# A change to a kernel

A Trainium2 kernel in Tile for eight cores. Each change is traced through the code before it is run; then its result is given, and at the end why.

## The inputs

From the reference program:

~~~python
D_MODEL = 1024
BATCH = 1
SEQ = 256
DEPTH = 2
CHUNK = 64
N_MIXERS = 2
LRU_WIDTH = D_MODEL
LRU_BLOCKS = 8
LRU_BLOCK = LRU_WIDTH // LRU_BLOCKS
CONV_WIDTH = 4
LRU_C = 8.0
FOX_HEADS = 16
FOX_HEAD_DIM = D_MODEL // FOX_HEADS
Q_BLOCK = 2 * CHUNK
D_FF = 7 * D_MODEL // 2
N_EXPERTS = 8
TOP_K = 2
RMS_EPS = 1e-6
N_LRU = (DEPTH + 1) // 2
N_FOX = DEPTH // 2
N_DENSE = (DEPTH + 1) // 2
N_MOE = DEPTH // 2
kernel_name = "hybrid_rglru_fox_moe_trunk"
_drawn_inputs = setup_float32
def setup_float32(seed: int = 0) -> dict:
    key = jax.random.key(0)
    ks = jax.random.split(key, 24)
    f32 = jnp.float32
    nrm = lambda k, shape, s: jax.random.normal(k, shape, f32) * s
    D = D_MODEL
    u = jax.random.uniform(ks[8], (N_LRU, LRU_WIDTH), f32, minval=0.9, maxval=0.999)
    a0 = u ** (1.0 / LRU_C)
    log_lambda = jnp.log(a0) - jnp.log1p(-a0)
    return {
        "x": nrm(ks[0], (BATCH, SEQ, D), 1.0),
        "norm_mix": 1.0 + nrm(ks[1], (DEPTH, D), 0.01),
        "norm_ffn": 1.0 + nrm(ks[2], (DEPTH, D), 0.01),
        "lru_w_in": nrm(ks[3], (N_LRU, D, 2 * LRU_WIDTH), D ** -0.5),
        "lru_conv_w": nrm(ks[4], (N_LRU, CONV_WIDTH, LRU_WIDTH), CONV_WIDTH ** -0.5),
        "lru_conv_b": nrm(ks[5], (N_LRU, LRU_WIDTH), 0.01),
        "lru_w_a": nrm(ks[6], (N_LRU, LRU_BLOCKS, LRU_BLOCK, LRU_BLOCK), LRU_BLOCK ** -0.5),
        "lru_b_a": nrm(ks[7], (N_LRU, LRU_WIDTH), 0.01),
        "lru_w_x": nrm(ks[9], (N_LRU, LRU_BLOCKS, LRU_BLOCK, LRU_BLOCK), LRU_BLOCK ** -0.5),
        "lru_b_x": nrm(ks[10], (N_LRU, LRU_WIDTH), 0.01),
        "lru_log_lambda": log_lambda,
        "lru_w_out": nrm(ks[11], (N_LRU, LRU_WIDTH, D), LRU_WIDTH ** -0.5),
        "fox_w_in": nrm(ks[12], (N_FOX, D, 4 * D + FOX_HEADS), D ** -0.5),
        "fox_b_f": jax.random.uniform(ks[13], (N_FOX, FOX_HEADS), f32, minval=1.0, maxval=6.0),
        "fox_q_gain": 1.0 + nrm(ks[14], (N_FOX, FOX_HEAD_DIM), 0.01),
        "fox_k_gain": 1.0 + nrm(ks[15], (N_FOX, FOX_HEAD_DIM), 0.01),
        "fox_w_out": nrm(ks[16], (N_FOX, D, D), D ** -0.5),
        "ffn_w_gate": nrm(ks[17], (N_DENSE, D, D_FF), D ** -0.5),
        "ffn_w_up": nrm(ks[18], (N_DENSE, D, D_FF), D ** -0.5),
        "ffn_w_down": nrm(ks[19], (N_DENSE, D_FF, D), D_FF ** -0.5),
        "moe_router": nrm(ks[20], (N_MOE, D, N_EXPERTS), D ** -0.5),
        "moe_w_gate": nrm(ks[21], (N_MOE, N_EXPERTS, D, D_FF), D ** -0.5),
        "moe_w_up": nrm(ks[22], (N_MOE, N_EXPERTS, D, D_FF), D ** -0.5),
        "moe_w_down": nrm(ks[23], (N_MOE, N_EXPERTS, D_FF, D), D_FF ** -0.5),
    }
def setup_float32(seed=0):
    import zlib
    import numpy as np
    out = dict(_drawn_inputs(seed))
    spreads = {}
    factors = {'lru_b_a': 8.0, 'lru_b_x': 4.031, 'fox_q_gain': 4.012, 'fox_k_gain': 4.042}
    for name, (base, spread) in spreads.items():
        noise = np.random.default_rng([zlib.crc32(name.encode()), seed]).standard_normal(out[name].shape)
        drawn = base * np.exp(spread * noise) if base else spread * noise
        out[name] = __import__('jax').numpy.asarray(drawn.astype(out[name].dtype))
    for name, factor in factors.items():
        out[name] = (out[name] * factor).astype(out[name].dtype)
    return out
def setup_inputs():
    return {k: jnp.asarray(v).astype(jnp.bfloat16) for k, v in setup_float32(0).items()}
~~~

## The kernel

This version passes the check below. Parts that the changes do not touch are left out, as marked.

~~~python
from concourse import mybir
from concourse.masks import make_identity
import concourse.bass as bass
BF = mybir.dt.bfloat16
F32 = mybir.dt.float32
HF = mybir.dt.float16
ACTF = mybir.ActivationFunctionType
ALU = mybir.AluOpType
AX = mybir.AxisListType
ALLC = ("core_a", "core_b", "hbm")
G = [list(range(8))]
EPS = 1e-6
NEG = -1.0e30
def input_shard_spec():
    return {
# ... lines 16 to 21 left out
        "lru_b_x": (None, ALLC),
        "lru_log_lambda": (None, ALLC),
        "lru_w_out": (None, None, ALLC),
        "fox_w_out": (None, None, ALLC),
# ... lines 26 to 31 stand in the diff
    }
def kernel(tc, ins, outs):
    nc = tc.nc
    S, D, FF, E = 256, 1024, 448, 8
    FT, FP = 4, 112
    bulk_dmas = []
    def bulk(out, in_, depth=2):
        i = nc.sync.dma_start(out=out, in_=in_)
        if len(bulk_dmas) >= depth:
            tc.add_manual_dep(i.ins, bulk_dmas[-depth].ins.name,
                              mybir.DependencyInfo(mybir.DependencyClass.Sync, mybir.DependencyReason.DATA),
# ... lines 43 to 58 stand in the diff
                n = mybir.dt.size(dt)
                for d in shape[1:]:
                    n *= d
                if n <= 512 or name.endswith("_r") or name == "x0s":
                    return ap0.tile(shape, dt, name=name, tag=tag or name)
                if n <= 1056:
                    return p1k.tile(shape, dt, name=name, tag="t1k")
                if n <= 2048:
                    return p2k.tile(shape, dt, name=name, tag="t2k")
                return p4k.tile(shape, dt, name=name, tag="t4k")
        def bank(name, dt=F32, n=512):
            return pp.tile([128, n], dt, name=name, tag="b")
# ... lines 71 to 77 stand in the diff
        q.dma_start(out=prm[16:18, :], in_=ins["norm_ffn"][:, :])
        nc.sync.dma_start(out=prm[18:19, :], in_=ins["norm_mix"][1:2, bass.ds(pid * 128, 128)])
        q.dma_start(out=prm[32:36, :], in_=ins["lru_conv_w"][0])
        for r, nm in ((36, "lru_conv_b"), (37, "lru_b_a"), (38, "lru_b_x"), (39, "lru_log_lambda")):
            q.dma_start(out=prm[r : r + 1, :], in_=ins[nm][:, :])
        for r, nm in ((40, "fox_q_gain"), (41, "fox_k_gain")):
# ... lines 84 to 92 left out
        q.dma_start(out=w_a[:, 1, :], in_=ins["lru_w_x"][0, 0])
        xs = ap.tile([128, 2, 128], BF, name="xs")
        nc.sync.dma_start(out=xs[:], in_=ins["x"][0][:, bass.ds(pid * 128, 128)].rearrange("(n p) d -> p n d", p=128))
        bf2 = cp.tile([128, 2], BF, name="bf2")
# ... lines 97 to 109 stand in the diff
        wqkg = wp.tile([128, 8, 3, 128], BF, name="wqkg")
        wvf = wp.tile([128, 8, 130], BF, name="wvf")
        fw = ins["fox_w_in"][0]
        for j, blk in ((0, 0), (1, 1), (2, 3)):
            bulk(wqkg[:, :, j, :], fw[:, bass.ds(pid * 128 + blk * D, 128)].rearrange("(k p) c -> p k c", p=128))
        bulk(wvf[:, :, 0:128], fw[:, bass.ds(pid * 128 + 2 * D, 128)].rearrange("(k p) c -> p k c", p=128))
# ... lines 116 to 140 stand in the diff
        nc.vector.tensor_copy(pv[:], pps[:, 0:48])
        g_ffn0, g_ffn1, g_mix1 = pv[:, 16:17], pv[:, 17:18], pv[:, 18:19]
        sp = cp.tile([128, 8], F32, name="sp")
# ... lines 144 to 151 stand in the diff
        psp4 = cp.tile([128, 1], F32, name="psp4")
        nc.vector.tensor_scalar(psp4[:], sp[:, 5:6], 4.0, None, ALU.mult)
        hb = cp.tile([128, 2], F32, name="hb")
        nc.vector.tensor_scalar(hb[:], pv[:, 37:39], 0.5, None, ALU.mult)
        qg = cp.tile([128, 1], F32, name="qg")
        nc.vector.tensor_scalar(qg[:], pv[:, 40:41], 0.125, None, ALU.mult)
        def allgather(name, mine, small=None):
            every = ap.tile([128, 8, S], mine.dtype, name=name)
            shared = [every[:]]
            if small is not None:
                sev = ap.tile([128, 8, 2], F32, name=name + "_ss")
                shared.append(sev[:])
            with tc.collective(replica_groups=G, shared_outs=shared, sems=len(shared)) as cc:
                inc = cc.remote_dma_broadcast_einops(every[:], mine, remote_sem=cc.sems[0], repeat="R p f -> S p R f")
                if small is not None:
                    inc2 = cc.remote_dma_broadcast_einops(sev[:], small, remote_sem=cc.sems[1], repeat="R p f -> S p R f")
                cc.wait_inc(cc.sems[0], inc, acquire=[every[:]])
                if small is not None:
                    cc.wait_inc(cc.sems[1], inc2, acquire=[sev[:]])
            if small is None:
                return every
            return every, sev
        epst = cp.tile([128, 1], F32, name="epst")
        nc.vector.memset(epst[:], EPS)
        two = cp.tile([128, 1], F32, name="two")
        nc.vector.memset(two[:], 2.0)
        def rsqrt(out, in_, name):
# ... lines 179 to 193 stand in the diff
            o = ap.tile([128, 2], F32, name=name + "_lso")
            nc.vector.tensor_copy(o[:], ps[:, 0:2])
            return o
# ... lines 197 to 204 stand in the diff
            for n in range(2):
                nc.tensor.matmul(ps[:, n * 128 : n * 128 + 128], lhsT=rb[:, n], rhs=identf[:], start=True, stop=True)
            rs = ap.tile([128, S], F32, name=name + "_rs")
            nc.scalar.copy(rs[:], ps[:, 0:S])
            return rs, rt
        def norms_all(sev, name):
            ss = ap.tile([128, 2], F32, name=name + "_sst")
            nc.vector.tensor_reduce(ss[:], sev[:].rearrange("p r n -> p n r"), AX.X, ALU.add)
            return norms(ss[:], name)
        def finish(name, ps, resid, g):
            xr = ap.tile([128, S], F32, name=name + "_r")
# ... lines 216 to 220 left out
        for hk in range(2):
            tp = bank("tp", BF, 1024)
# ... lines 223 to 226 left out
            src = tp[:].rearrange("p (k t) -> p k t", k=4)
            for kk in range(4):
                k = hk * 4 + kk
                if hk == 0:
                    nc.vector.tensor_scalar(xT[:, k], src[:, kk], pv[:, k : k + 1], None, ALU.mult)
                else:
                    nc.scalar.mul(xT[:, k], src[:, kk], pv[:, k : k + 1])
# ... lines 234 to 240 stand in the diff
        x0s = ap.tile([128, S], F32, name="x0s")
        nc.vector.tensor_copy(x0s[:], tps[:, 0:S])
        yx = bank("yx")
# ... lines 244 to 246 left out
        rs0, _ = norms(ss0[:], "n0")
        xpad = ap.tile([128, S + 4], F32, name="xpad")
        nc.vector.memset(xpad[:, 0:4], 0.0)
        nc.vector.tensor_tensor(xpad[:, 4:], yx[:, S:], rs0[:], ALU.mult)
# ... lines 251 to 257 stand in the diff
            nc.vector.scalar_tensor_tensor(xc[:], xpad[:, 1 + j : 1 + j + S], pv[:, 32 + j : 33 + j], xc[:], ALU.mult, ALU.add)
        xcb = ap.tile([128, S], HF, name="xcb")
        nc.vector.tensor_copy(xcb[:], xc[:])
        gp = bank("gp")
        for j in range(2):
# ... lines 263 to 284 stand in the diff
        nc.vector.tensor_tensor_scan(hs[:], aa[:], bb[:], 0.0, ALU.mult, ALU.add)
        g1 = ap.tile([128, S], HF, name="g1")
        nc.vector.tensor_tensor(g1[:], hs[:], gy[:], ALU.mult)
        g1a = allgather("g1a", g1[:])
        def out_proj(name, w, acts, resid, g):
            ps = bank(name + "_ps")
            for k in range(8):
                nc.tensor.matmul(ps[:, 0:S], lhsT=w[:, k, :], rhs=acts[:, k], start=(k == 0), stop=(k == 7))
            return finish(name, ps[:, 0:S], resid, g)
# ... lines 294 to 296 left out
        for hj in range(2):
            gpt, upt = bank("fg"), bank("fu")
# ... lines 299 to 306 left out
            if hj == 0:
                rs1, _ = norms_all(x1e, "n1")
        af = ap.tile([FP, FT, S], HF, name="af")
        rs1b = rs1[0:FP].unsqueeze(1).broadcast_to([FP, 2, S])
        for hj in range(2):
# ... lines 312 to 318 stand in the diff
        def rs_partials(name, banks, resid, g):
            snd = ap.tile([128, 8, S], HF, name=name + "_snd")
            for i, b in enumerate(banks):
                dst = snd[:, 2 * i : 2 * i + 2].rearrange("p a t -> p (a t)")
                if i % 2 == 0:
                    nc.vector.tensor_copy(dst, b[:])
                else:
                    nc.scalar.copy(dst, b[:])
            rcv = ap.tile([128, 8, S], HF, name=name + "_rcv")
            with tc.collective(replica_groups=G, shared_outs=[rcv[:]], sems=1) as cc:
                (r,) = cc.sems
                inc = cc.remote_dma_broadcast_einops(rcv[:], snd[:], remote_sem=r, rearrange="R p S f -> S p R f")
                cc.wait_inc(r, inc, acquire=[rcv[:]])
            ps = bank(name + "_sum")
            for k in range(8):
                nc.tensor.matmul(ps[:, 0:S], lhsT=ident[:], rhs=rcv[:, k], start=(k == 0), stop=(k == 7))
            if g is None:
                xn = ap.tile([128, S], BF, name=name + "_b")
                nc.vector.tensor_tensor(xn[:], ps[:, 0:S], resid[:], ALU.add)
                return xn
            return finish(name, ps[:, 0:S], resid, g)
        dbanks = []
        for i in range(4):
            b = bank("fd")
            for a in range(2):
                dt = 2 * i + a
                for j in range(FT):
# ... lines 346 to 351 stand in the diff
        for j in range(2):
            for k in range(8):
                nc.tensor.matmul(qk[:, j * S : j * S + S], lhsT=wqkg[:, k, j, :], rhs=x2a[:, k], start=(k == 0), stop=(k == 7))
        rs2, rt = norms_all(x2e, "n2")
# ... lines 356 to 363 left out
        for n in range(2):
            nc.vector.scalar_tensor_tensor(fz[:, n], vf[:, n * S + 128 : n * S + 130], rt[:, n : n + 1], bf2[:], ALU.mult, ALU.add)
        fa = ap.tile([128, 4], F32, name="fa")
# ... lines 367 to 375 stand in the diff
        nc.vector.tensor_copy(lhi[:], lf[:])
        llo = ap.tile([128, 4], BF, name="llo")
        nc.vector.tensor_tensor(llo[:], lf[:], lhi[:], ALU.subtract)
# ... lines 379 to 384 stand in the diff
        nc.vector.tensor_tensor(qk2[:], qks[:], qks[:], ALU.mult)
        qss = bank("qss")
        nc.tensor.matmul(qss[:], lhsT=bones[:], rhs=qk2[:].rearrange("p j t -> p (j t)"), start=True, stop=True)
# ... lines 388 to 398 left out
        for n in range(2):
            for h in range(2):
                nc.vector.tensor_scalar(vz[:, n, h, h * 64 : h * 64 + 64], vf[:, n * S + h * 64 : n * S + h * 64 + 64], rt[:, n : n + 1], None, ALU.mult)
        gs = ap.tile([128, S], F32, name="gs")
# ... lines 403 to 409 stand in the diff
        dg = ap.tile([128, 2, 2, 128], HF, name="dg")
        for qb in range(2):
            sc = bank("sc")
            nk = (qb + 1) * 128
            for h in range(2):
                o = sc[:, h * S : h * S + nk]
                nc.tensor.matmul(o, lhsT=qz[:, h, qb * 128 : qb * 128 + 128], rhs=kn[:, 0:nk], start=True, stop=False)
                for n in range(qb + 1):
                    for hl in range(2):
                        nc.tensor.matmul(o[:, n * 128 : nk], lhsT=lfb[:, hl, n * 2 + h, :], rhs=ucum[:, n, n * 128 : nk], start=False, stop=False)
                nc.tensor.matmul(o[:, qb * 128 : nk], lhsT=ident[:], rhs=cmask[:], start=False, stop=True)
# ... lines 421 to 427 stand in the diff
                nc.vector.tensor_scalar(dg[:, qb, h], ident[:], rsm[:, h : h + 1], None, ALU.mult)
        pT = ap.tile([128, 6, 128], HF, name="pT")
        ptp = [bank("ptp0"), bank("ptp1")]
        slots = [(0, 0, 0), (0, 1, 0), (1, 0, 0), (1, 0, 1), (1, 1, 0), (1, 1, 1)]
        for i, (qb, h, kb) in enumerate(slots):
# ... lines 433 to 438 left out
        for qb in range(2):
            mm = [(i, s) for i, s in enumerate(slots) if s[0] == qb]
            for c, (i, (_, h, kb)) in enumerate(mm):
                nc.tensor.matmul(oT[:, qb * 128 : qb * 128 + 128], lhsT=vz[:, kb, h, :], rhs=pT[:, i], start=(c == 0), stop=(c == len(mm) - 1))
        gsg = ap.tile([128, S], F32, name="gsg")
        nc.vector.tensor_scalar(gth[:], gth[:], 1.0, None, ALU.add)
        nc.vector.reciprocal(gsg[:], gth[:])
# ... lines 446 to 528 stand in the diff
~~~

## The check

Each version is built for the chip and then run in the instruction-level simulator with its race detector on. The run must end, and the outputs must be finite and agree with the reference within bounds. A version can fail by a data race, a semaphore race, a deadlock, NaN or inf, wrong values, a read of memory that it has not written, or a refusal by the build. The simulator fills memory that was never written with NaN and refuses most reads of bytes that still belong to an earlier tile. Tile gives a tile its slot at its first write; tiles of one tag take their slots in the order in which the code first writes them, while other ready work may be reordered; a deadlock over slots is found when the kernel is built.

## Change 1, to the kernel above

~~~diff
--- before.py
+++ after.py
@@ -26,6 +26,7 @@
         "ffn_w_gate": (None, None, ALLC),
         "ffn_w_up": (None, None, ALLC),
         "ffn_w_down": (None, ALLC, None),
+        "moe_router": (None, ALLC, None),
         "moe_w_gate": (None, None, None, ALLC),
         "moe_w_up": (None, None, None, ALLC),
         "moe_w_down": (None, None, ALLC, None),
@@ -43,16 +44,35 @@
                               reason="keep the DMA queue short")
         bulk_dmas.append(i)
         return i
+    from contextlib import ExitStack
+    early = ExitStack()
     with (
         tc.sbuf_pool(name="const", bufs=1) as cp,
-        tc.sbuf_pool(name="act", bufs=1) as ap0,
-        tc.sbuf_pool(name="t1k", bufs=14) as p1k,
-        tc.sbuf_pool(name="t2k", bufs=6) as p2k,
-        tc.sbuf_pool(name="t4k", bufs=8) as p4k,
-        tc.sbuf_pool(name="wts", bufs=1) as wp,
-        tc.sbuf_pool(name="moew", bufs=3) as mw,
+        tc.sbuf_pool(name="moea", bufs=1) as ma,
         tc.psum_pool(name="ps", bufs=8) as pp,
     ):
+        fp = early.enter_context(tc.sbuf_pool(name="ffnw", bufs=1))
+        wp = early.enter_context(tc.sbuf_pool(name="wts", bufs=1))
+        ap0 = early.enter_context(tc.sbuf_pool(name="act", bufs=1))
+        p1k = early.enter_context(tc.sbuf_pool(name="t1k", bufs=10))
+        p2k = early.enter_context(tc.sbuf_pool(name="t2k", bufs=5))
+        p4k = early.enter_context(tc.sbuf_pool(name="t4k", bufs=4))
+        act_state = {"last": None, "pending": None}
+        NOSYNC = mybir.DependencyInfo(mybir.DependencyClass.NoSync, mybir.DependencyReason.DATA)
+        def act(*args, **kw):
+            i = nc.scalar.activation(*args, **kw)
+            if act_state["pending"] is not None:
+                tc.add_manual_dep(i.ins, act_state["pending"].ins.name, NOSYNC, reason="table set")
+                act_state["pending"] = None
+            act_state["last"] = i
+            return i
+        def table(name):
+            p = nc.scalar.preload_act_table_set(name)
+            if act_state["last"] is not None:
+                tc.add_manual_dep(p.ins, act_state["last"].ins.name, NOSYNC, reason="table set")
+            act_state["pending"] = p
+        LNEXP = "natural_log_exp_and_others"
+        table(LNEXP)
         class ap:
             @staticmethod
             def tile(shape, dt, name, tag=None):
@@ -71,7 +91,7 @@
         pid = nc.sync.partition_id()
         xt = ap.tile([128, 2, D], BF, name="xt")
         nc.sync.dma_start(out=xt[:], in_=ins["x"][0].rearrange("(n p) d -> p n d", p=128))
-        prm = cp.tile([48, 128], BF, name="prm")
+        prm = ap0.tile([48, 128], BF, name="prm")
         nc.vector.memset(prm[:], 0.0)
         q = nc.scalar
         q.dma_start(out=prm[0:16, :], in_=ins["norm_mix"][:, :].rearrange("l (k p) -> (l k) p", p=128))
@@ -97,13 +117,13 @@
         nc.sync.dma_start(out=bf2[:], in_=ins["fox_b_f"][:, bass.ds(pid * 2, 2)].partition_broadcast(128) if False else ins["fox_b_f"][:, bass.ds(pid * 2, 2)].broadcast_to([128, 2]))
         wo1 = wp.tile([128, 8, 128], BF, name="wo1")
         bulk(wo1[:], ins["lru_w_out"][0].rearrange("(k p) c -> p k c", p=128))
-        wfg = wp.tile([128, 8, FF], BF, name="wfg")
-        wfu = wp.tile([128, 8, FF], BF, name="wfu")
+        wfg = fp.tile([128, 8, FF], BF, name="wfg")
+        wfu = fp.tile([128, 8, FF], BF, name="wfu")
         for w, nm in ((wfg, "ffn_w_gate"), (wfu, "ffn_w_up")):
             for hk in range(2):
                 bulk(w[:, hk * 4 : hk * 4 + 4, :],
                      ins[nm][0].rearrange("(k p) f -> p k f", p=128)[:, hk * 4 : hk * 4 + 4, :])
-        wfd = wp.tile([FP, FT, D], BF, name="wfd")
+        wfd = fp.tile([FP, FT, D], BF, name="wfd")
         for hk in range(2):
             bulk(wfd[:, hk * 2 : hk * 2 + 2, :],
                  ins["ffn_w_down"][0].rearrange("(k p) f -> p k f", p=FP)[:, hk * 2 : hk * 2 + 2, :])
@@ -116,25 +136,48 @@
         bulk(wvf[:, :, 128:130], fw[:, bass.ds(pid * 2 + 4 * D, 2)].rearrange("(k p) c -> p k c", p=128))
         wo2 = wp.tile([128, 8, 128], BF, name="wo2")
         bulk(wo2[:], ins["fox_w_out"][0].rearrange("(k p) c -> p k c", p=128))
-        wr = wp.tile([128, 8, E], BF, name="wr")
-        bulk(wr[:], ins["moe_router"][0].rearrange("(k p) e -> p k e", p=128))
+        wr = cp.tile([128, E], BF, name="wr")
+        nc.scalar.dma_start(out=wr[:], in_=ins["moe_router"][0])
+        gbc = cp.tile([128, 128], BF, name="gbc")
+        nc.scalar.dma_start(out=gbc[:], in_=ins["norm_ffn"][1:2, :].broadcast_to([128, 128]))
+        WB = 2 * 7168 + 8192
+        def load_expert(pool, e, off):
+            wg = pool.tile([128, 8, FF], BF, name="wg%d" % e, offset=off)
+            wu = pool.tile([128, 8, FF], BF, name="wu%d" % e, offset=off + 7168)
+            wd = pool.tile([128, FT, D], BF, name="wd%d" % e, offset=off + 14336)
+            nc.vector.memset(wd[0:64, 3, :], 0.0)
+            for w, nm in ((wg, "moe_w_gate"), (wu, "moe_w_up")):
+                for hk in range(2):
+                    bulk(w[:, hk * 4 : hk * 4 + 4, :],
+                         ins[nm][0, e].rearrange("(k p) f -> p k f", p=128)[:, hk * 4 : hk * 4 + 4, :])
+            src = ins["moe_w_down"][0, e]
+            bulk(wd[:, 0:3, :], src[0:384, :].rearrange("(k p) f -> p k f", p=128))
+            bulk(wd[64:128, 3, :], src[384:448, :])
+            return wg, wu, wd
+        experts = [load_expert(ma, e, e * WB) for e in range(4)]
         ident = cp.tile([128, 128], BF, name="ident")
         make_identity(nc, ident[:])
-        ones = cp.tile([128, 128], BF, name="ones")
-        nc.vector.memset(ones[:], 1.0 / D)
-        bones = cp.tile([128, 128], BF, name="bones")
+        bones = ap0.tile([128, 128], BF, name="bones")
         nc.vector.memset(bones[:], 0.0)
         for h in range(2):
             nc.vector.memset(bones[h * 64 : h * 64 + 64, h * 64 : h * 64 + 64], 1.0 / 64)
-        ucum = cp.tile([128, 2, S], BF, name="ucum")
+        ucum = ap0.tile([128, 2, S], BF, name="ucum")
         nc.gpsimd.memset(ucum[:], -1.0)
         for n in range(2):
             nc.gpsimd.affine_select(out=ucum[:, n, :], in_=ucum[:, n, :], pattern=[[1, S]], compare_op=ALU.is_ge,
                                     fill=0.0, base=-128 * n, channel_multiplier=-1)
-        cmask = cp.tile([128, 128], BF, name="cmask")
+        cmask = ap0.tile([128, 128], BF, name="cmask")
         nc.gpsimd.memset(cmask[:], 0.0)
         nc.gpsimd.affine_select(out=cmask[:], in_=cmask[:], pattern=[[-1, 128]], compare_op=ALU.is_ge,
                                 fill=NEG, base=0, channel_multiplier=1)
+        one128 = cp.tile([128, 128], BF, name="one128")
+        nc.vector.memset(one128[:], 1.0)
+        ustr = cp.tile([128, 128], BF, name="ustr")
+        nc.gpsimd.memset(ustr[:], 1.0)
+        nc.gpsimd.affine_select(out=ustr[:], in_=ustr[:], pattern=[[1, 128]], compare_op=ALU.is_gt,
+                                fill=0.0, base=0, channel_multiplier=-1)
+        iot = cp.tile([128, 512], HF, name="iot")
+        nc.gpsimd.iota(iot[:], pattern=[[1, 512]], base=0, channel_multiplier=0, allow_small_or_imprecise_dtypes=True)
         pps = bank("pps", BF, 1024)
         nc.tensor.transpose(pps[:, 0:48], prm[:], ident[0:48, 0:48])
         pv = cp.tile([128, 48], F32, name="pv")
@@ -144,8 +187,8 @@
         nc.vector.tensor_scalar(sp[:, 0:1], pv[:, 39:40], -1.0, None, ALU.mult)
         nc.vector.tensor_scalar(sp[:, 1:2], sp[:, 0:1], 0.0, None, ALU.max)
         nc.vector.scalar_tensor_tensor(sp[:, 2:3], sp[:, 0:1], -1.0, sp[:, 0:1], ALU.mult, ALU.min)
-        nc.scalar.activation(sp[:, 3:4], sp[:, 2:3], ACTF.Exp)
-        nc.scalar.activation(sp[:, 4:5], sp[:, 3:4], ACTF.Ln, bias=1.0)
+        act(sp[:, 3:4], sp[:, 2:3], ACTF.Exp)
+        act(sp[:, 4:5], sp[:, 3:4], ACTF.Ln, bias=1.0)
         nc.vector.tensor_tensor(sp[:, 5:6], sp[:, 1:2], sp[:, 4:5], ALU.add)
         nsp4 = cp.tile([128, 1], F32, name="nsp4")
         nc.vector.tensor_scalar(nsp4[:], sp[:, 5:6], -4.0, None, ALU.mult)
@@ -179,15 +222,15 @@
             n = in_.free_size()
             ln = ap.tile([128, n], F32, name=name + "_ln")
             lnv = ln[:]
-            nc.scalar.activation(lnv, in_, ACTF.Ln, bias=epst[:])
-            nc.scalar.activation(out, lnv, ACTF.Exp, scale=-0.5)
+            act(lnv, in_, ACTF.Ln, bias=epst[:])
+            act(out, lnv, ACTF.Exp, scale=-0.5)
         ones1 = cp.tile([128, 1], F32, name="ones1")
         nc.vector.memset(ones1[:], 1.0)
-        identf = cp.tile([128, 128], F32, name="identf")
+        identf = ap0.tile([128, 128], F32, name="identf")
         nc.vector.tensor_copy(identf[:], ident[:])
         def local_ss(xr, name):
             sq = ap.tile([128, S], F32, name=name + "_sq")
-            nc.scalar.activation(sq[:], xr, ACTF.Square)
+            act(sq[:], xr, ACTF.Square)
             ps = bank(name + "_lss")
             for n in range(2):
                 nc.tensor.matmul(ps[:, n : n + 1], lhsT=sq[:, n * 128 : n * 128 + 128], rhs=ones1[:], start=True, stop=True)
@@ -197,8 +240,8 @@
         def norms(ss, name):
             rt = ap.tile([128, 2], F32, name=name + "_rt")
             ln = ap.tile([128, 2], F32, name=name + "_lnt")
-            nc.scalar.activation(ln[:], ss, ACTF.Ln, bias=epst[:], scale=1.0 / D)
-            nc.scalar.activation(rt[:], ln[:], ACTF.Exp, scale=-0.5)
+            act(ln[:], ss, ACTF.Ln, bias=epst[:], scale=1.0 / D)
+            act(rt[:], ln[:], ACTF.Exp, scale=-0.5)
             rb = ap.tile([128, 2, 128], F32, name=name + "_rb")
             nc.vector.tensor_copy(rb[:], rt[:].unsqueeze(2).broadcast_to([128, 2, 128]))
             ps = bank(name + "_rsp")
@@ -234,7 +277,7 @@
         ss0 = ap.tile([128, 2], F32, name="ss0")
         for n in range(2):
             junk = p2k.tile([128, D], BF, name="junk", tag="t2k")
-            nc.scalar.activation(junk[:], xt[:, n], ACTF.Square, accum_out=ss0[:, n : n + 1])
+            act(junk[:], xt[:, n], ACTF.Square, accum_out=ss0[:, n : n + 1])
         tps = bank("tps", BF, 1024)
         for n in range(2):
             nc.tensor.transpose(tps[:, n * 128 : n * 128 + 128], xs[:, n, :], ident[:])
@@ -251,7 +294,7 @@
         yy = ap.tile([128, S], F32, name="yy")
         nc.vector.tensor_tensor(yy[:], yx[:, 0:S], rs0[:], ALU.mult)
         gy = ap.tile([128, S], F32, name="gy")
-        nc.scalar.activation(gy[:], yy[:], ACTF.Gelu_apprx_tanh)
+        act(gy[:], yy[:], ACTF.Gelu_apprx_tanh)
         xc = ap.tile([128, S], F32, name="xc")
         nc.vector.tensor_scalar(xc[:], xpad[:, 1 : 1 + S], pv[:, 32:33], pv[:, 36:37], ALU.mult, ALU.add)
         for j in range(1, 4):
@@ -263,22 +306,23 @@
             nc.tensor.matmul(gp[:, j * S : j * S + S], lhsT=w_a[:, j, :], rhs=xcb[:], start=True, stop=True)
         th = ap.tile([128, 2, S], F32, name="th")
         for j in range(2):
-            nc.scalar.activation(th[:, j], gp[:, j * S : j * S + S], ACTF.Tanh, bias=hb[:, j : j + 1], scale=0.5)
+            act(th[:, j], gp[:, j * S : j * S + S], ACTF.Tanh, bias=hb[:, j : j + 1], scale=0.5)
         tl = ap.tile([128, S], F32, name="tl")
-        nc.scalar.activation(tl[:], th[:, 0], ACTF.Tanh, bias=psp4[:], scale=psp4[:])
+        act(tl[:], th[:, 0], ACTF.Tanh, bias=psp4[:], scale=psp4[:])
+        table(LNEXP)
         aa = ap.tile([128, S], F32, name="aa")
-        nc.scalar.activation(aa[:], th[:, 0], ACTF.Exp, bias=nsp4[:], scale=nsp4[:])
+        act(aa[:], th[:, 0], ACTF.Exp, bias=nsp4[:], scale=nsp4[:])
         gx = ap.tile([128, S], F32, name="gx")
         nc.vector.scalar_tensor_tensor(gx[:], th[:, 1], 1.0, xc[:], ALU.add, ALU.mult)
         nc.vector.tensor_scalar(tl[:], tl[:], 1e-18, None, ALU.max)
         l1 = ap.tile([128, S], F32, name="l1")
-        nc.scalar.activation(l1[:], tl[:], ACTF.Ln)
+        act(l1[:], tl[:], ACTF.Ln)
         l2 = ap.tile([128, S], F32, name="l2")
-        nc.scalar.activation(l2[:], tl[:], ACTF.Ln, scale=2.0, bias=two[:])
+        act(l2[:], tl[:], ACTF.Ln, scale=2.0, bias=two[:])
         lv = ap.tile([128, S], F32, name="lv")
         nc.vector.tensor_tensor(lv[:], l1[:], l2[:], ALU.subtract)
         ml = ap.tile([128, S], F32, name="ml")
-        nc.scalar.activation(ml[:], lv[:], ACTF.Exp, scale=0.5)
+        act(ml[:], lv[:], ACTF.Exp, scale=0.5)
         bb = ap.tile([128, S], F32, name="bb")
         nc.vector.tensor_tensor(bb[:], ml[:], gx[:], ALU.mult)
         hs = ap.tile([128, S], F32, name="hs")
@@ -312,7 +356,7 @@
             z = ap.tile([FP, 2, S], F32, name="z", tag="z%d" % hj)
             nc.vector.tensor_tensor(z[:], gps[hj][0:FP].rearrange("p (j t) -> p j t", j=2), rs1b, ALU.mult)
             sg = ap.tile([FP, 2, S], F32, name="sg", tag="sg%d" % hj)
-            nc.scalar.activation(sg[:], z[:], ACTF.Silu)
+            act(sg[:], z[:], ACTF.Silu)
             u = ap.tile([FP, 2, S], F32, name="u", tag="u%d" % hj)
             nc.vector.tensor_tensor(u[:], ups[hj][0:FP].rearrange("p (j t) -> p j t", j=2), rs1b, ALU.mult)
             nc.vector.tensor_tensor(af[:, hj * 2 : hj * 2 + 2], sg[:], u[:], ALU.mult)
@@ -346,6 +390,7 @@
                     nc.tensor.matmul(b[:, a * S : a * S + S], lhsT=wfd[:, j, dt * 128 : dt * 128 + 128], rhs=af[:, j],
                                      start=(j == 0), stop=(j == FT - 1))
             dbanks.append(b)
+        table(LNEXP)
         x2b, x2q, x2s = rs_partials("x2", dbanks, x1s, g_mix1)
         x2a, x2e = allgather("x2a", x2b[:], x2q[:])
         qk = bank("qk")
@@ -367,9 +412,9 @@
         fzf = fz[:].rearrange("p a b -> p (a b)")
         nc.vector.scalar_tensor_tensor(fa[:], fzf, -1.0, fzf, ALU.mult, ALU.min)
         fe = ap.tile([128, 4], F32, name="fe")
-        nc.scalar.activation(fe[:], fa[:], ACTF.Exp)
+        act(fe[:], fa[:], ACTF.Exp)
         fl = ap.tile([128, 4], F32, name="fl")
-        nc.scalar.activation(fl[:], fe[:], ACTF.Ln, bias=1.0)
+        act(fl[:], fe[:], ACTF.Ln, bias=1.0)
         lf = ap.tile([128, 4], F32, name="lf")
         nc.vector.scalar_tensor_tensor(lf[:], fzf, 0.0, fl[:], ALU.min, ALU.subtract)
         lhi = ap.tile([128, 4], BF, name="lhi")
@@ -379,6 +424,11 @@
         lfb = ap.tile([128, 2, 4, 128], BF, name="lfb")
         nc.vector.tensor_copy(lfb[:, 0], lhi[:].unsqueeze(2).broadcast_to([128, 4, 128]))
         nc.vector.tensor_copy(lfb[:, 1], llo[:].unsqueeze(2).broadcast_to([128, 4, 128]))
+        x2tp = bank("x2tp")
+        for n in range(2):
+            nc.tensor.transpose(x2tp[:, n * 128 : n * 128 + 128], x2s[:, n * 128 : n * 128 + 128], identf[:])
+        x2t = ap0.tile([128, 2, 128], F32, name="x2t")
+        nc.vector.tensor_copy(x2t[:].rearrange("p a b -> p (a b)"), x2tp[:, 0:S])
         qks = ap.tile([128, 2, S], F32, name="qks")
         nc.vector.tensor_tensor(qks[:], qk[:].rearrange("p (j t) -> p j t", j=2), rs2[:].unsqueeze(1).broadcast_to([128, 2, S]), ALU.mult)
         qk2 = ap.tile([128, 2, S], HF, name="qk2")
@@ -403,7 +453,7 @@
         nc.vector.tensor_tensor(gs[:], gT[:, 0:S], rs2[:], ALU.mult)
         nc.vector.tensor_scalar(gs[:], gs[:], -80.0, None, ALU.max)
         gth = ap.tile([128, S], F32, name="gth")
-        nc.scalar.activation(gth[:], gs[:], ACTF.Exp, scale=-1.0)
+        act(gth[:], gs[:], ACTF.Exp, scale=-1.0)
         pr = ap.tile([128, 2, 2, S], HF, name="pr")
         mx = ap.tile([128, 2, 2], F32, name="mx")
         sm = ap.tile([128, 2, 2], F32, name="sm")
@@ -421,7 +471,7 @@
             scv = sc[:].rearrange("p (h k) -> p h k", h=2)[:, :, 0:nk]
             nc.vector.tensor_reduce(mx[:, qb], scv, AX.X, ALU.max, negate=True)
             for h in range(2):
-                nc.scalar.activation(pr[:, qb, h, 0:nk], scv[:, h], ACTF.Exp, bias=mx[:, qb, h : h + 1], accum_out=sm[:, qb, h : h + 1])
+                act(pr[:, qb, h, 0:nk], scv[:, h], ACTF.Exp, bias=mx[:, qb, h : h + 1], accum_out=sm[:, qb, h : h + 1])
             rsm = ap.tile([128, 2], F32, name="rsm", tag="rsm%d" % qb)
             nc.vector.reciprocal(rsm[:], sm[:, qb])
             for h in range(2):
@@ -446,83 +496,203 @@
         og = ap.tile([128, S], HF, name="og")
         nc.vector.tensor_tensor(og[:], oT[:, 0:S], gsg[:], ALU.mult)
         oga = allgather("oga", og[:])
-        x3b, x3q, x3s = out_proj("x3", wo2, oga, x2s, g_ffn1)
-        x3a, x3e = allgather("x3a", x3b[:], x3q[:])
-        rs3, _ = norms_all(x3e, "n3")
-        hn = ap.tile([128, 8, S], HF, name="hn")
+        wrf = cp.tile([128, E], F32, name="wrf")
+        nc.vector.tensor_copy(wrf[:], wr[:])
+        psT = bank("psT")
         for k in range(8):
-            nc.vector.tensor_tensor(hn[:, k], x3a[:, k], rs3[:], ALU.mult)
-        lg = bank("lg")
+            nc.tensor.matmul(psT[:, 0:S], lhsT=wo2[:, k, :], rhs=oga[:, k], start=(k == 0), stop=(k == 7))
+        x3T = ap.tile([128, S], F32, name="x3T")
+        nc.vector.tensor_tensor(x3T[:], psT[:, 0:S], x2s[:], ALU.add)
+        x3gT = ap.tile([128, S], F32, name="x3gT")
+        nc.vector.tensor_scalar(x3gT[:], x3T[:], g_ffn1, None, ALU.mult)
+        sq3 = ap.tile([128, S], F32, name="sq3")
+        act(sq3[:], x3T[:], ACTF.Square)
+        lps = bank("lps")
+        for n in range(2):
+            t = slice(n * 128, n * 128 + 128)
+            nc.tensor.matmul(lps[:, n * 16 : n * 16 + 8], lhsT=x3gT[:, t], rhs=wrf[:], start=True, stop=True)
+            nc.tensor.matmul(lps[:, n * 16 + 8 : n * 16 + 9], lhsT=sq3[:, t], rhs=ones1[:], start=True, stop=True)
+        lsm = cp.tile([128, 2, 9], F32, name="lsm")
+        nc.vector.tensor_copy(lsm[:], lps[:, 0:32].rearrange("p (n c) -> p n c", n=2)[:, :, 0:9])
+        pst = bank("pst")
         for n in range(2):
             for k in range(8):
-                nc.tensor.matmul(lg[:, n * 8 : n * 8 + 8], lhsT=hn[:, k, n * 128 : n * 128 + 128], rhs=wr[:, k, :], start=(k == 0), stop=(k == 7))
-        ls = ap.tile([128, 2, 8], F32, name="ls")
-        nc.vector.tensor_copy(ls[:].rearrange("p a b -> p (a b)"), lg[:, 0:16])
-        m8 = ap.tile([128, 2, 8], F32, name="m8")
+                nc.tensor.matmul(pst[:, n * 128 : n * 128 + 128], lhsT=oga[:, k, n * 128 : n * 128 + 128], rhs=wo2[:, k, :],
+                                 start=(k == 0), stop=(k == 7))
+        x3t = cp.tile([128, 2, 128], F32, name="x3t")
+        nc.vector.tensor_tensor(x3t[:], pst[:, 0:S].rearrange("p (n d) -> p n d", n=2), x2t[:], ALU.add)
+        x3g = ap0.tile([128, 2, 128], BF, name="x3g")
+        nc.vector.tensor_tensor(x3g[:], x3t[:], gbc[:].unsqueeze(1).broadcast_to([128, 2, 128]), ALU.mult)
+        x3a = cp.tile([128, 8, 2, 128], BF, name="x3a")
+        l3a = cp.tile([128, 8, 2, 9], F32, name="l3a")
+        with tc.collective(replica_groups=G, shared_outs=[l3a[:], x3a[:]], sems=2) as cc:
+            inc = cc.remote_dma_broadcast_einops(l3a[:], lsm[:], remote_sem=cc.sems[0], repeat="R p n c -> S p R n c")
+            inc2 = cc.remote_dma_broadcast_einops(x3a[:], x3g[:], remote_sem=cc.sems[1], repeat="R p n d -> S p R n d")
+            cc.wait_inc(cc.sems[0], inc, acquire=[l3a[:]])
+            cc.wait_inc(cc.sems[1], inc2, acquire=[x3a[:]])
+        lgs = cp.tile([128, 2, 9], F32, name="lgs")
+        nc.vector.tensor_reduce(lgs[:], l3a[:].rearrange("p r n c -> p n c r"), AX.X, ALU.add)
+        lnt3 = cp.tile([128, 2], F32, name="lnt3")
+        act(lnt3[:], lgs[:, :, 8], ACTF.Ln, bias=epst[:], scale=1.0 / D)
+        rt3 = cp.tile([128, 2], F32, name="rt3")
+        act(rt3[:], lnt3[:], ACTF.Exp, scale=-0.5)
+        ls = cp.tile([128, 2, 8], F32, name="ls")
+        nc.vector.tensor_tensor(ls[:], lgs[:, :, 0:8], rt3[:].unsqueeze(2).broadcast_to([128, 2, 8]), ALU.mult)
+        m8 = cp.tile([128, 2, 8], F32, name="m8")
+        i8 = cp.tile([128, 2, 8], mybir.dt.uint32, name="i8")
         for n in range(2):
             nc.vector.max(m8[:, n], ls[:, n])
-        dv = ap.tile([128, 2], F32, name="dv")
-        nc.vector.tensor_tensor(dv[:], m8[:, :, 0], m8[:, :, 1], ALU.subtract)
-        th2 = ap.tile([128, 2], F32, name="th2")
-        nc.scalar.activation(th2[:], dv[:], ACTF.Exp, scale=-1.0)
-        w12 = ap.tile([128, 2, 2], F32, name="w12")
-        t21 = ap.tile([128, 2], F32, name="t21")
+            nc.vector.max_index(i8[:, n], m8[:, n], ls[:, n])
+        i8f = cp.tile([128, 2, 2], F32, name="i8f")
+        nc.vector.tensor_copy(i8f[:], i8[:, :, 0:2])
+        M12 = cp.tile([128, 2, 2, 8], F32, name="M12")
+        for n in range(2):
+            nc.vector.tensor_tensor(M12[:, n], iot[:, 0:8].unsqueeze(1).broadcast_to([128, 2, 8]),
+                                    i8f[:, n].unsqueeze(2).broadcast_to([128, 2, 8]), ALU.is_equal)
+        M = cp.tile([128, 2, 8], BF, name="M")
+        nc.vector.tensor_tensor(M[:], M12[:, :, 0], M12[:, :, 1], ALU.add)
+        rps = bank("rps")
+        nc.tensor.matmul(rps[:, 0:8], lhsT=ustr[:], rhs=M[:, 0], start=True, stop=True)
+        nc.tensor.matmul(rps[:, 8:16], lhsT=one128[:], rhs=M[:, 0], start=True, stop=False)
+        nc.tensor.matmul(rps[:, 8:16], lhsT=ustr[:], rhs=M[:, 1], start=False, stop=True)
+        nc.tensor.matmul(rps[:, 16:24], lhsT=one128[:], rhs=M[:, 0], start=True, stop=False)
+        nc.tensor.matmul(rps[:, 16:24], lhsT=one128[:], rhs=M[:, 1], start=False, stop=True)
+        rk = cp.tile([128, 3, 8], F32, name="rk")
+        nc.vector.tensor_copy(rk[:].rearrange("p a b -> p (a b)"), rps[:, 0:24])
+        no = cp.tile([128, 2, 8], F32, name="no")
+        nc.vector.tensor_scalar(no[:, 0], rk[:, 2], 1.0, None, ALU.max)
+        incl = cp.tile([128, 8], F32, name="incl")
+        nc.vector.tensor_tensor_scan(incl[:], one128[:, 0:8], rk[:, 2], 0.0, ALU.mult, ALU.add)
+        nc.vector.tensor_tensor(no[:, 1], incl[:], rk[:, 2], ALU.subtract)
+        noi = cp.tile([1, 16], mybir.dt.int32, name="noi")
+        nc.vector.tensor_copy(noi[:], no[0:1].rearrange("p a b -> p (a b)"))
+        rkp = cp.tile([128, 2, 8], F32, name="rkp")
+        nc.vector.scalar_tensor_tensor(rkp[:], rk[:, 0:2], 1000.0, M[:], ALU.add, ALU.mult)
+        nc.vector.tensor_scalar(rkp[:], rkp[:], -1000.0, None, ALU.add)
+        dv = cp.tile([128, 2], F32, name="dv")
+        nc.vector.tensor_tensor(dv[:], m8[:, :, 1], m8[:, :, 0], ALU.subtract)
+        th2 = cp.tile([128, 2], F32, name="th2")
+        act(th2[:], dv[:], ACTF.Exp)
+        table("silu_and_others")
+        t21 = cp.tile([128, 2], F32, name="t21")
         nc.vector.tensor_scalar(t21[:], th2[:], 1.0, None, ALU.add)
+        w12 = cp.tile([128, 2, 2], F32, name="w12")
         nc.vector.reciprocal(w12[:, :, 0], t21[:])
         nc.vector.tensor_tensor(w12[:, :, 1], w12[:, :, 0], th2[:], ALU.mult)
-        cb = ap.tile([128, 2, 8], BF, name="cb")
-        for n in range(2):
-            c2 = ap.tile([128, 2, 8], F32, name="c2", tag="c2%d" % n)
-            for j in range(2):
-                nc.vector.tensor_scalar(c2[:, j], ls[:, n], m8[:, n, j : j + 1], w12[:, n, j : j + 1], ALU.is_equal, ALU.mult)
-            nc.vector.tensor_tensor(cb[:, n], c2[:, 0], c2[:, 1], ALU.add)
-        cbb = ap.tile([128, 8, S], BF, name="cbb")
-        cbx = ap.tile([128, 2, 8, 128], BF, name="cbx")
-        for n in range(2):
-            nc.vector.tensor_copy(cbx[:, n], cb[:, n].unsqueeze(2).broadcast_to([128, 8, 128]))
-        for i in range(4):
-            b = bank("cbp")
-            for a in range(2):
+        sl = cp.tile([128, 2, 8], F32, name="sl")
+        nc.vector.tensor_tensor(sl[:], rk[:, 0:2], no[:, 1:2].broadcast_to([128, 2, 8]), ALU.add)
+        slm = cp.tile([128, 2, 2, 8], F32, name="slm")
+        nc.vector.tensor_tensor(slm[:], M12[:], sl[:].unsqueeze(2).broadcast_to([128, 2, 2, 8]), ALU.mult)
+        s12 = cp.tile([128, 2, 2], F32, name="s12")
+        nc.vector.tensor_reduce(s12[:], slm[:], AX.X, ALU.add)
+        CT = cp.tile([128, 2, 512], BF, name="CT", tag="am1")
+        ct2 = cp.tile([128, 512], BF, name="ct2", tag="msg1")
+        for n in range(2):
+            nc.gpsimd.tensor_scalar(CT[:, n], iot[:], s12[:, n, 0:1], w12[:, n, 0:1], ALU.is_equal, ALU.mult)
+            nc.gpsimd.tensor_scalar(ct2[:], iot[:], s12[:, n, 1:2], w12[:, n, 1:2], ALU.is_equal, ALU.mult)
+            nc.gpsimd.tensor_tensor(CT[:, n], CT[:, n], ct2[:], ALU.add)
+        cps = bank("cps", BF, 1024)
+        for sb in range(4):
+            for n in range(2):
+                nc.tensor.transpose(cps[:, sb * S + n * 128 : sb * S + n * 128 + 128], CT[:, n, sb * 128 : sb * 128 + 128], ident[:])
+        C = cp.tile([128, 4, S], BF, name="C")
+        nc.vector.tensor_copy(C[:].rearrange("p a b -> p (a b)"), cps[:])
+        def regs_of(eng, lo, n, lo_val, hi_val):
+            rr = [eng.alloc_register("r%s%d" % (eng.engine.name, lo + i)) for i in range(n)]
+            eng.load(rr, noi[0:1, lo : lo + n])
+            return [eng.snap(r, min_val=lo_val, max_val=hi_val) for r in rr]
+        nval = regs_of(nc.tensor, 0, 8, 1, 256)
+        offv = {nc.vector: regs_of(nc.vector, 8, 8, 0, 512), nc.scalar: regs_of(nc.scalar, 8, 8, 0, 512)}
+        srs = [nc.tensor.shape_register(e) for e in range(8)]
+        for e in range(8):
+            nc.tensor.move_shape([srs[e]], [[(1, nval[e])]])
+        early.close()
+        with tc.sbuf_pool(name="moeb", bufs=1, reuse_waits="tile") as mb:
+            experts += [load_expert(mb, e, (e - 4) * WB) for e in range(4, 8)]
+            ypk = ma.tile([128, 8, 768], BF, name="ypk", offset=0)
+            mbk = [bank("mb%d" % i) for i in range(8)]
+            for b in mbk:
+                nc.tensor.matmul(b[:], lhsT=ident[:], rhs=iot[:], start=True, stop=True)
+            Pes, hgs, ams, sgs = [None] * 8, [None] * 8, [None] * 8, {}
+            def onehot(e):
+                Pe = cp.tile([128, 2, S], BF, name="Pe", tag="Pe%d" % (e % 2))
                 for n in range(2):
-                    nc.tensor.matmul(b[:, a * S + n * 128 : a * S + n * 128 + 128], lhsT=cbx[:, n, 2 * i + a, :], rhs=ident[:], start=True, stop=True)
-            nc.vector.tensor_copy(cbb[:, 2 * i : 2 * i + 2].rearrange("p a t -> p (a t)"), b[:])
-        obanks = [bank("ob%d" % i) for i in range(4)]
-        for e in range(E):
-            wg = mw.tile([128, 8, FF], BF, name="wg")
-            wu = mw.tile([128, 8, FF], BF, name="wu")
-            wd = mw.tile([FP, FT, D], BF, name="wd")
-            bulk(wg[:], ins["moe_w_gate"][0, e].rearrange("(k p) f -> p k f", p=128))
-            bulk(wu[:], ins["moe_w_up"][0, e].rearrange("(k p) f -> p k f", p=128))
-            bulk(wd[:], ins["moe_w_down"][0, e].rearrange("(k p) f -> p k f", p=FP))
-            am = ap.tile([FP, FT, S], HF, name="am", tag="am%d" % (e % 2))
-            for hj in range(2):
-                gpt, upt = bank("mg"), bank("mu")
-                for dst, w in ((gpt, wg), (upt, wu)):
-                    for jj in range(2):
-                        j = hj * 2 + jj
-                        for k in range(8):
-                            nc.tensor.matmul(dst[0:FP, jj * S : jj * S + S], lhsT=w[:, k, j * FP : j * FP + FP], rhs=hn[:, k],
-                                             start=(k == 0), stop=(k == 7))
-                sg = ap.tile([FP, 2, S], BF, name="msg", tag="msg%d" % hj)
-                nc.scalar.activation(sg[:].rearrange("p a t -> p (a t)"), gpt[0:FP], ACTF.Silu)
-                sc2 = ap.tile([FP, 2, S], BF, name="msc", tag="msc%d" % hj)
-                nc.gpsimd.tensor_tensor(sc2[:], sg[:], cbb[0:FP, e : e + 1].broadcast_to([FP, 2, S]), ALU.mult)
-                nc.vector.tensor_tensor(am[:, hj * 2 : hj * 2 + 2], upt[0:FP].rearrange("p (j t) -> p j t", j=2), sc2[:], ALU.mult)
-            for i in range(4):
-                for a in range(2):
-                    dt = 2 * i + a
-                    for j in range(FT):
-                        nc.tensor.matmul(obanks[i][:, a * S : a * S + S], lhsT=wd[:, j, dt * 128 : dt * 128 + 128], rhs=am[:, j],
-                                         start=(e == 0 and j == 0 and a == 0), stop=(e == E - 1 and j == FT - 1), skip_group_check=True)
-        yb = rs_partials("y", obanks, x3s, None)
-        ya = allgather("ya", yb[:])
-        yo = ap.tile([128, 2, D], BF, name="yo")
-        for n in range(2):
-            tp = bank("otp", BF, 1024)
-            for k in range(8):
-                nc.tensor.transpose(tp[:, k * 128 : k * 128 + 128], ya[:, k, n * 128 : n * 128 + 128], ident[:])
-            if n == 0:
-                nc.vector.tensor_copy(yo[:, n], tp[:])
-            else:
-                nc.scalar.copy(yo[:, n], tp[:])
-            nc.sync.dma_start(out=outs[0][0, n * 128 : n * 128 + 128, :], in_=yo[:, n])
+                    nc.vector.tensor_scalar(Pe[:, n], iot[:, 0:S], rkp[:, n, e : e + 1], rt3[:, n : n + 1], ALU.is_equal, ALU.mult)
+                Pes[e] = Pe
+            def gather(e):
+                hg = cp.tile([128, 8, S], BF, name="hg", tag="hg%d" % (e % 2))
+                for i in range(4):
+                    b = mbk[i % 2]
+                    for kk in range(2):
+                        k = 2 * i + kk
+                        for n in range(2):
+                            nc.tensor.matmul(b[:, kk * S : kk * S + S].shape_from_register(srs[e]), lhsT=x3a[:, k, n, :],
+                                             rhs=Pes[e][:, n, :].shape_from_register(srs[e]), start=(n == 0), stop=(n == 1))
+                    dst = hg[:, 2 * i : 2 * i + 2].rearrange("p a t -> p (a t)")
+                    if i % 2 == 0:
+                        nc.vector.tensor_copy(dst, b[:])
+                    else:
+                        nc.scalar.copy(dst, b[:])
+                hgs[e] = hg
+            FO = (0, 128, 256, 320)
+            def gate_up(e):
+                wg, wu, _ = experts[e]
+                am = cp.tile([128, FT, S], BF, name="am", tag="am%d" % (e % 2))
+                for hj in range(2):
+                    gpt, upt = mbk[2 + hj * 2], mbk[3 + hj * 2]
+                    for dst, w in ((gpt, wg), (upt, wu)):
+                        for jj in range(2):
+                            f0 = FO[hj * 2 + jj]
+                            for k in range(8):
+                                nc.tensor.matmul(dst[:, jj * S : jj * S + S].shape_from_register(srs[e]), lhsT=w[:, k, f0 : f0 + 128],
+                                                 rhs=hgs[e][:, k, :].shape_from_register(srs[e]), start=(k == 0), stop=(k == 7))
+                    sg = cp.tile([128, 512], BF, name="msg", tag="msg%d" % hj)
+                    act(sg[:], gpt[:], ACTF.Silu)
+                    nc.vector.tensor_tensor(am[:, hj * 2 : hj * 2 + 2].rearrange("p a t -> p (a t)"), upt[:], sg[:], ALU.mult)
+                ams[e] = am
+            def down(e):
+                wd = experts[e][2]
+                for i in range(4):
+                    b = mbk[6 + i % 2]
+                    for a in range(2):
+                        dt = 2 * i + a
+                        for j in range(FT):
+                            nc.tensor.matmul(b[:, a * S : a * S + S].shape_from_register(srs[e]), lhsT=wd[:, j, dt * 128 : dt * 128 + 128],
+                                             rhs=ams[e][:, j, :].shape_from_register(srs[e]), start=(j == 0), stop=(j == FT - 1))
+                    src = b[:].rearrange("p (a t) -> p a t", a=2)
+                    if i % 2 == 0:
+                        nc.vector.tensor_copy(ypk[:, 2 * i : 2 * i + 2, bass.ds(offv[nc.vector][e], S)], src)
+                    else:
+                        nc.scalar.copy(ypk[:, 2 * i : 2 * i + 2, bass.ds(offv[nc.scalar][e], S)], src)
+            onehot(0)
+            gather(0)
+            for e in range(8):
+                if e + 1 < 8:
+                    onehot(e + 1)
+                    gather(e + 1)
+                gate_up(e)
+                down(e)
+            rcv = ma.tile([128, 8, 512], BF, name="rcv", offset=WB)
+            with tc.collective(replica_groups=G, shared_outs=[rcv[:]], sems=1) as cc:
+                inc = cc.remote_dma_broadcast_einops(rcv[:], ypk[:, :, 0:512], remote_sem=cc.sems[0], rearrange="R p S f -> S p R f")
+                cc.wait_inc(cc.sems[0], inc, acquire=[rcv[:]])
+            tsp = mbk[0]
+            for sb in range(4):
+                for r in range(8):
+                    nc.tensor.matmul(tsp[:, sb * 128 : sb * 128 + 128], lhsT=rcv[:, r, sb * 128 : sb * 128 + 128], rhs=ident[:],
+                                     start=(r == 0), stop=(r == 7))
+            tsb = cp.tile([128, 4, 128], BF, name="tsb", tag="msg0")
+            nc.vector.tensor_copy(tsb[:, 0:2].rearrange("p a d -> p (a d)"), tsp[:, 0:256])
+            nc.scalar.copy(tsb[:, 2:4].rearrange("p a d -> p (a d)"), tsp[:, 256:512])
+            fps = mbk[1]
+            for n in range(2):
+                for sb in range(4):
+                    nc.tensor.matmul(fps[:, n * 128 : n * 128 + 128], lhsT=C[:, sb, n * 128 : n * 128 + 128], rhs=tsb[:, sb, :],
+                                     start=(sb == 0), stop=(sb == 3))
+            yo = cp.tile([128, 2, 128], BF, name="yo")
+            nc.vector.tensor_tensor(yo[:], fps[:, 0:S].rearrange("p (n d) -> p n d", n=2), x3t[:], ALU.add)
+            ya = ma.tile([128, 2, 8, 128], BF, name="ya", offset=2 * WB)
+            with tc.collective(replica_groups=G, shared_outs=[ya[:]], sems=1) as cc:
+                inc = cc.remote_dma_broadcast_einops(ya[:], yo[:], remote_sem=cc.sems[0], repeat="R p n d -> S p n R d")
+                cc.wait_inc(cc.sems[0], inc, acquire=[ya[:]])
+            nc.sync.dma_start(out=outs[0][0].rearrange("(n p) d -> p n d", p=128), in_=ya[:].rearrange("p n r d -> p n (r d)"))
~~~

### Trace

1. Hunks in order.
 - Sharding: `moe_router` becomes `(None, ALLC, None)`.
 - Pools: `moea` and `ffnw` are new, `ffnw` on the stack `early`; `wts`, `act` and the t1k/t2k/t4k pools move onto that stack, the last three with 10/5/4 slots; `moew` goes. `act()` and `table()` wrap ScalarE with NoSync edges.
 - Constants: `prm`, `bones`, `ucum`, `cmask`, `identf` move to `ap0`; `ones` goes; `gbc`, `one128`, `ustr`, `iot` arrive; `wr` becomes [128, 8]; experts 0 to 3 load early.
 - Activations are renamed; `x2tp`/`x2t` are added.
 - Tail: token-major x3, local router, slot numbers, runtime-shaped expert matmuls, `ypk`, one exchange, combine, output gather.

2. Fewer slots: does a slot wait on something later? t4k has 4 slots, taken by `xt`, the xT tile, `g1a`, the x1 gather, `x2_snd`, `x2_rcv`, `x2a`, `oga`. Each is consumed by the stage that feeds the next, so about two live together. t2k has 5: in the FFN the first writes run z0, sg0, u0, af, z1, sg1, u1; z0 ends with its Silu, sg0 and u0 end at the first half of `af`, leaving af, z1, sg1, u1. t1k has 10: the recurrence peaks near gy, xc, tl, aa, gx, l1, l2, lv, eight tiles. Some attention tiles lie in left-out lines; printed ones (`lfb`, `qks`, `pr`, `pT`, `qk2`, `vz`, `dg`, `gs`, `gth`) stay below the counts. No cycle shows.

3. Space. Expert bytes: WB = 22528, four are 90112 for `ma` and 90112 for `mb`. The limit is about 208 KiB (the Trainium skill's SBUF page), so `cp` may hold about 32600 in the late phase. `cp` is: hg 8192, x3a 4096, am 4096, msg 2048, Pe 2048, C 2048, x3t 1024, iot 1024, ident/gbc/one128/ustr 1024, l3a 576, yo 512, which is 26688; about 40 small tiles padded to 32 bytes add about 2.3 KiB. That is roughly 29000, some 3.5 KiB under. Small left-out constants would have to exceed that; the printed users need only a few [128, 1] columns. Early phase: 29000 + 90112 + ffnw 22528 + wts about 16928 + pools 10560 + 10240 + 16384 = 195752, plus `act` near 12000, which fits.

4. `early.close()` then `moeb`: is a closed tile touched later? The later code reads `ident`, `iot`, `x3a`, `rkp`, `rt3`, `C`, `x3t`, `CT`: all `cp`. `x3g` and `wo2` are read before the close. `moeb` tiles start on the old addresses with `reuse_waits="tile"`, so loads wait for the old tiles' readers, all of which precede in code. The memset on Vector for experts 4 to 7 waits only for earlier work. Closed.

5. Activation order: each `table` edge points to the last activation issued and the next activation points to the preload. All edges follow code order, as does the order in which tiles of one tag take their slots, so these two alone cannot form a ring. Correctness of the set: Silu in the FFN and Gelu have no preload; the Trainium skill's ScalarE page says a load is put before every activation that needs one.

6. x2 and x3 in token order. `x2tp` transposes F32 `x2s` with F32 `identf` into F32, columns 0 to 255. `pst[t, d]` = oga^T wo2, with oga's K the feature partition; plus `x2t` gives x3 in token order. `psT` gives the same transposed. `gbc` is this core's 128 gains along the free axis, matching `g_ffn1` along partitions. Each vector op has at most one PSUM input. Closed.

7. Router. `wr` now has this core's 128 rows, `x3gT` has the same 128 features, so `lps` columns n*16 to n*16+7 are partial logits and column n*16+8 the partial square sum. The view copied reads only columns 0 to 8 and 16 to 24, all written. `l3a` is [128, 8, 2, 9]; the reduce over r gives whole logits, then `rt3`. Two semaphores serve two broadcasts and each wait names its own. Closed.

8. Ranks. `ustr[p, i]` is 1 for i > p; `rps[:, 0:8]` ranks tokens 0 to 127, columns 8 to 15 add the whole first block, columns 16 to 23 the totals. Does a later start=True spoil an open group? Each pair closes before the next starts in the bank, so clearing the bits harms nothing. `rkp` is rank where selected: (rank+1000)*1-1000, else -1000. `incl` minus count is the exclusive offset. `noi` holds max(n,1) in 0 to 7 and offsets in 8 to 15. Ranges 1..256 and 0..512 hold, since each token picks an expert once and 512 picks exist. Closed.

9. Weights: m2-m1, exp, w1 = 1/(1+e), w2 = w1*e: a two-way softmax. `s12` sums M12 times slot over experts, a global slot below 512. iot in fp16 holds 0 to 511 exactly. `CT` is [128, 2, 512] bf16, 2048 bytes, as the `am1` slot; `ct2` 1024 bytes, as `msg1`. `am` of expert 1 and `msg` of hj 1 wait for their readers. GpSimd touches SBUF only. Closed.

10. Banks: `mbk` takes all eight PSUM slots after `cps`; every earlier bank's readers precede, and no bank is requested later. The `ident` by `iot` matmul writes all 512 columns, so reads past n_e find finite numbers, at most 511 or later products. Does stale data leak? `hg` columns past n are copied but rhs is limited by `srs[e]` to n columns in gate, up and down. Closed.

11. Expert loop. e = 0: onehot(0), gather(0), then onehot(1), gather(1) into hg1, gate_up(0), down(0). e = 3: gather(4) rewrites hg0 after gate_up(2) read it. e = 7: no gather. Gather: lhsT `x3a[:, k, n, :]` has token K and feature M, `Pe` selects and scales by rt3. Gate blocks start at 0, 128, 256, 320; block 3 repeats 320 to 383 on partitions 0 to 63, where `wd[0:64, 3]` is 0, and partitions 64 to 127 are rows 384 to 447. No double count.

12. `ypk`: 8*768*2 = 12288 bytes at offset 0, over wg0 and wu0 (0 to 14335), not wd0. First write is in down(0), after gate_up(0), the last use of both. Expert e writes 256 columns from off_e; its surplus is overwritten by expert e+1, which starts at off_e + n_e. Is that order kept? Even pairs are always VectorE, odd always ScalarE, and Tile orders overlapping writes. An empty expert writes columns wholly replaced later, or starts at 512. Columns 0 to 511 are all final; 512+256 = 768 is in bounds.

13. Combine. `rcv` (8192 bytes at WB) lies over wg1 and part of wu1, `ya` at 2*WB over wg2, long finished; `shared_outs` declares them for the remote writers. `rcv[d, r, slot]` summed over r with `ident` gives [slot, d]; `C[slot, token]` contracts slots. `tsp` is read by VectorE and ScalarE in one bank, a collision by the Trainium skill's PSUM page if simultaneous; Tile serializes two engines on one bank of a tensor. The output `(r d)` order restores 1024 features.

14. Removed `ones`: no printed line reads it; `norms` uses `scale=1.0 / D` and `local_ss` uses `ones1`. Left-out lines were untouched. The loss of `moew` takes no separate wait.

15. Weighing: no fault was found. The riskiest access is the dynamic write to `ypk` over wg0, closed by gate_up(0) preceding down(0), and by ascending offsets. Remaining doubt lies in the narrow late SBUF total and the runtime-shaped matmul interface. The forecast is a pass.

Verdict before the run: it passes the check (chance of passing: 77 in 100).

### Result

The version passed the check.

## Why change 1 passed

A near version read memory that it had not written, or went out of bounds:

~~~text
concourse.bass_interp.WorkerFailure: Worker process crashed during simulation: 1 (exit code 1), 2 (exit code 1), 3 (exit code 1), 4 (exit code 1), 5 (exit code 1), 6 (exit code 1), 8 (exit code 1)
Worker 1 raised RuntimeError: Attempt to read data for psum tensor gb_1008 (id: 37) accessed memory that's potentially conflicting with
- yx_303 (line 90, id: 5)
- fu_455 (line 90, id: 14)
- ptp0_725 (line 90, 
~~~

From that version to this one:

~~~diff
--- before.py
+++ after.py
@@ -611,4 +611,7 @@
             experts += [load_expert(mb, e, (e - 4) * WB) for e in range(4, 8)]
             ypk = ma.tile([128, 8, 768], BF, name="ypk", offset=0)
+            mbk = [bank("mb%d" % i) for i in range(8)]
+            for b in mbk:
+                nc.tensor.matmul(b[:], lhsT=ident[:], rhs=iot[:], start=True, stop=True)
             Pes, hgs, ams, sgs = [None] * 8, [None] * 8, [None] * 8, {}
             def onehot(e):
@@ -620,5 +623,5 @@
                 hg = cp.tile([128, 8, S], BF, name="hg", tag="hg%d" % (e % 2))
                 for i in range(4):
-                    b = bank("gb")
+                    b = mbk[i % 2]
                     for kk in range(2):
                         k = 2 * i + kk
@@ -637,5 +640,5 @@
                 am = cp.tile([128, FT, S], BF, name="am", tag="am%d" % (e % 2))
                 for hj in range(2):
-                    gpt, upt = bank("mg"), bank("mu")
+                    gpt, upt = mbk[2 + hj * 2], mbk[3 + hj * 2]
                     for dst, w in ((gpt, wg), (upt, wu)):
                         for jj in range(2):
@@ -651,5 +654,5 @@
                 wd = experts[e][2]
                 for i in range(4):
-                    b = bank("ob")
+                    b = mbk[6 + i % 2]
                     for a in range(2):
                         dt = 2 * i + a
@@ -674,5 +677,5 @@
                 inc = cc.remote_dma_broadcast_einops(rcv[:], ypk[:, :, 0:512], remote_sem=cc.sems[0], rearrange="R p S f -> S p R f")
                 cc.wait_inc(cc.sems[0], inc, acquire=[rcv[:]])
-            tsp = bank("tsp")
+            tsp = mbk[0]
             for sb in range(4):
                 for r in range(8):
@@ -682,5 +685,5 @@
             nc.vector.tensor_copy(tsb[:, 0:2].rearrange("p a d -> p (a d)"), tsp[:, 0:256])
             nc.scalar.copy(tsb[:, 2:4].rearrange("p a d -> p (a d)"), tsp[:, 256:512])
-            fps = bank("fps")
+            fps = mbk[1]
             for n in range(2):
                 for sb in range(4):
~~~

The expert matmuls can write only part of their banks. Through `shape_from_register(srs[e])`, each 256-column half receives `nval[e]` columns, between 1 and 256. The copies, the Silu and the multiply by `sg` still read full width: `b[:]`, `gpt[:]`, `upt[:]` and `src`.

The near version took a fresh `bank("gb")` four times in each gather. Its run stopped on a read of `gb_1008` that conflicted with `yx_303`, `fu_455` and `ptp0_725`, earlier tiles of the one tag `"b"`. The message does not print the reading instruction. Only the two copies of `b[:]` in `gather` read a `gb` tile, so it is one of them, reaching columns that the short matmul had not written.

The deciding rule is the check's own: most reads of bytes that still belong to an earlier tile are refused. This version takes eight banks once as `mbk` and fills each with `nc.tensor.matmul(b[:], lhsT=ident[:], rhs=iot[:], start=True, stop=True)`. All 512 columns then belong to the live tile and are finite, and no `bank()` call follows.

The surplus does no harm. Later matmuls take only the first `nval[e]` columns of `hgs` and `ams`. Surplus `ypk` columns are rewritten by the next expert, which starts at `off_e + n_e`, or lie at 512 and above, outside `ypk[:, :, 0:512]`.

On a chip. No chip run of this version is shown, and a pass in the simulator leaves that open.

The trace in hindsight. The forecast was right. Step 10 decided it: "writes all 512 columns, so reads past n_e find finite numbers". It also asked whether the surplus leaks, and step 12 finished that for `ypk`. Step 15 named the `ypk` write over `wg0` as riskiest, while the near run shows the partly written banks were the place that broke.

No step's conclusion proves false. One detail of step 4 does: it lists `CT` among the tiles read after `early.close()`, though the last readers of `CT`, the transposes into `cps`, come before it. `CT` lies in `cp`, so nothing turns on this.

The large-tile sum in step 3 recounts to 26688 bytes and the early total to 195752 with its own estimates. Steps 2 and 3 rested partly on left-out lines, and step 3 on estimates for small tiles and for `act`. The pass settles the slots, the space and the acceptance of runtime-shaped matmuls for the simulator and build only.

To carry over. When a matmul's width becomes a register value, check that every full-width read of its PSUM tile finds columns written under that same tile, and follow the surplus columns until something drops or overwrites them.
